# A change to a kernel

A Trainium2 kernel in Tile for eight cores. Each change is traced through the code before it is run; then its result is given, and at the end why.

## The inputs

From the reference program:

~~~python
D_MODEL = 1024
BATCH = 1
SEQ = 2048
DEPTH = 1
GRID_W = 64
CTX_LEN = 256
ROPE_THETA = 10000.0
Q_BLOCK = 128
EPS = 1e-6
MLA_HEADS = 6
MLA_NOPE = 64
MLA_ROPE = 32
MLA_V = 64
MLA_Q_RANK = 256
MLA_KV_RANK = 128
GQA_HEADS = 6
GQA_KV_HEADS = 2
GQA_HEAD_DIM = 64
CONV_WIDTH = 256
D_FF = 4 * D_MODEL
MLA_OUT = MLA_HEADS * MLA_V
GQA_OUT = GQA_HEADS * GQA_HEAD_DIM
MIX_WIDTH = MLA_OUT + GQA_OUT + CONV_WIDTH
GQA_KV_W = GQA_KV_HEADS * GQA_HEAD_DIM
KV_COLS = MLA_KV_RANK + MLA_ROPE + 2 * GQA_KV_W
Q_COLS = MLA_Q_RANK + GQA_HEADS * GQA_HEAD_DIM
IN_COLS = KV_COLS + Q_COLS + 3 * CONV_WIDTH
ALPHA = (2.0 * DEPTH) ** 0.25
BETA = (8.0 * DEPTH) ** -0.25
N_MOD = 6
kernel_name = "hybrid_mla_gqa_shortconv_dit_trunk"
_drawn_inputs = setup_float32
def setup_float32(seed: int = 0) -> dict:
    key = jax.random.key(0)
    ks = jax.random.split(key, 24)
    nrm = jax.random.normal
    f32 = jnp.float32
    d = D_MODEL
    return {
        "x": nrm(ks[0], (BATCH, SEQ, d), f32),
        "c": nrm(ks[1], (BATCH, d), f32),
        "ctx": nrm(ks[2], (BATCH, CTX_LEN, d), f32),
        "c_ctx": nrm(ks[3], (d,), f32),
        "w_ada": nrm(ks[4], (DEPTH, d, N_MOD * d), f32) * (0.5 * d ** -0.5),
        "b_ada": nrm(ks[5], (DEPTH, N_MOD * d), f32) * 0.01,
        "w_in": nrm(ks[6], (DEPTH, d, IN_COLS), f32) * d ** -0.5,
        "g_cq": 1.0 + 0.1 * nrm(ks[7], (DEPTH, MLA_Q_RANK), f32),
        "w_uq": nrm(ks[8], (DEPTH, MLA_Q_RANK, MLA_HEADS * (MLA_NOPE + MLA_ROPE)), f32) * MLA_Q_RANK ** -0.5,
        "g_ckv": 1.0 + 0.1 * nrm(ks[9], (DEPTH, MLA_KV_RANK), f32),
        "w_ukv": nrm(ks[10], (DEPTH, MLA_KV_RANK, MLA_HEADS * (MLA_NOPE + MLA_V)), f32) * MLA_KV_RANK ** -0.5,
        "g_qn": 1.0 + 0.1 * nrm(ks[11], (DEPTH, GQA_HEAD_DIM), f32),
        "g_kn": 1.0 + 0.1 * nrm(ks[12], (DEPTH, GQA_HEAD_DIM), f32),
        "w_conv": nrm(ks[13], (DEPTH, 3, CONV_WIDTH), f32) * 3.0 ** -0.5,
        "w_o": nrm(ks[14], (DEPTH, MIX_WIDTH, d), f32) * (BETA * MIX_WIDTH ** -0.5),
        "ln1_g": 1.0 + 0.1 * nrm(ks[15], (DEPTH, d), f32),
        "ln1_b": 0.02 * nrm(ks[16], (DEPTH, d), f32),
        "w_mlp1": nrm(ks[17], (DEPTH, d, D_FF), f32) * d ** -0.5,
        "w_mlp2": nrm(ks[18], (DEPTH, D_FF, d), f32) * (BETA * D_FF ** -0.5),
        "ln2_g": 1.0 + 0.1 * nrm(ks[19], (DEPTH, d), f32),
        "ln2_b": 0.02 * nrm(ks[20], (DEPTH, d), f32),
    }
def setup_float32(seed=0):
    import zlib
    import numpy as np
    out = dict(_drawn_inputs(seed))
    spreads = {}
    factors = {'ctx': 8.0,
     'c_ctx': 8.0,
     'b_ada': 6.302,
     'g_cq': 8.0,
     'w_uq': 7.373,
     'g_ckv': 8.0,
     'g_qn': 8.0,
     'g_kn': 8.0,
     'ln1_b': 2.875,
     'ln2_b': 2.957}
    for name, (base, spread) in spreads.items():
        noise = np.random.default_rng([zlib.crc32(name.encode()), seed]).standard_normal(out[name].shape)
        drawn = base * np.exp(spread * noise) if base else spread * noise
        out[name] = __import__('jax').numpy.asarray(drawn.astype(out[name].dtype))
    for name, factor in factors.items():
        out[name] = (out[name] * factor).astype(out[name].dtype)
    return out
def setup_inputs():
    return {k: jnp.asarray(v).astype(jnp.bfloat16) for k, v in setup_float32(0).items()}
~~~

## The kernel

This version passes the check below. Parts that the changes do not touch are left out, as marked.

~~~python
import numpy as np
import concourse.bass as bass
import concourse.tile as tile
from concourse import mybir
BF = mybir.dt.bfloat16
FH = mybir.dt.float16
F32 = mybir.dt.float32
ACT = mybir.ActivationFunctionType
ALU = mybir.AluOpType
AX = mybir.AxisListType
ALPHA = 2.0 ** 0.25
EPS = 1e-6
# ... lines 13 to 40 left out
def kernel(tc: tile.TileContext, ins: dict, outs: list) -> None:
# ... lines 42 to 53 left out
    with ExitStack() as es:
        cp = es.enter_context(tc.sbuf_pool(name="const", bufs=1))
        big = es.enter_context(tc.sbuf_pool(name="big", bufs=1))
        wk = es.enter_context(tc.sbuf_pool(name="wk", bufs=2))
        ps = es.enter_context(tc.psum_pool(name="ps", bufs=1))
        def S1(shape, dt=F32, name="s1"):
            return ps.tile(shape, dt, tag="s1", bufs=2, name=name)
        def S2(shape, dt=F32, name="s2"):
            return ps.tile(shape, dt, tag="s2", bufs=3, name=name)
        def PV(shape, dt=F32, name="pv"):
            return ps.tile(shape, dt, tag="pv", bufs=1, name=name)
# ... lines 65 to 71 left out
        VCMr = big.tile([32, 8, 390], FH, tag="VCMr", name="VCMr")
# ... lines 73 to 75 left out
        ccr = cp.tile([128, 2], BF, name="ccr")
        wada = big.tile([128, 6144], BF, tag="wada", name="wada")
        cstt = cp.tile([128, 2, 128], FH, name="cstt")
        ident = cstt[:, 0, :]
        swp = cstt[:, 1, :]
        xin = big.tile([128, 2, 1024], BF, tag="xin", name="xin")
        zin = big.tile([32, 1024], BF, tag="KTs", name="zin")
        winA = big.tile([128, 8, 1056], BF, tag="A1", name="winA")
        winB = big.tile([128, 8, 768], BF, tag="A2", name="winB")
        winv = ins["w_in"][0].rearrange("(j p) c -> p j c", p=128)
        prA = cp.tile([48, 128], BF, name="prA")
        prC = cp.tile([5, 128], BF, name="prC")
        prB = cp.tile([22, 128], BF, name="prB")
        rg = cp.tile([128, 2, 256], FH, name="rg")
        rm = cp.tile([96, 2, 256], FH, name="rm")
        wukv = cp.tile([128, 768], BF, name="wukv")
        wuq = cp.tile([128, 2, 576], BF, name="wuq")
# ... lines 93 to 98 left out
        nc.sync.dma_start(xin[:], ins["x"][0].rearrange("(t p) d -> p t d", p=128))
# ... lines 100 to 106 left out
        warm = cp.tile([128, 512], BF, name="warm")
        nc.vector.memset(warm[:], 1.0)
        epsc = cp.tile([128, 2], F32, name="epsc")
        nc.vector.memset(epsc[:, 0:1], EPS)
        nc.vector.memset(epsc[:, 1:2], EPS / ALPHA ** 2)
# ... lines 112 to 122 left out
        def send(k, dst, src, pat):
            return CC.remote_dma_broadcast_einops(dst, src, remote_sem=CC.sems[k], repeat=pat)
        def heat(n):
            w = PV([128, 512], name="wm")
            for _ in range(n):
                nc.tensor.matmul(w[:], lhsT=warm[:, 0:128], rhs=warm[:], start=True, stop=True)
        sc = cp.tile([128, 2], F32, name="sc")
        nc.scalar.activation(sc[:], ccr[:], ACT.Exp, scale=-1.0)
        nc.vector.tensor_scalar(sc[:], sc[:], 1.0, None, op0=ALU.add)
        nc.vector.reciprocal(sc[:], sc[:])
        sh = cp.tile([128, 2], FH, name="sh")
        nc.vector.tensor_tensor(sh[:], sc[:], ccr[:], op=ALU.mult)
        heat(5)
        adp = PV([128, 16, 2], name="adp")
        for t in range(16):
            nc.tensor.matmul(adp[:, t, :], lhsT=wada[:, t * 128:(t + 1) * 128], rhs=sh[:], start=True, stop=True)
        heat(3)
# ... lines 140 to 154 left out
        identb = cp.tile([128, 128], BF, name="identb")
        nc.vector.tensor_copy(identb[:], ident)
        PAD16 = 33632256.0
        KTs = big.tile([96, 6, 288], FH, tag="KTs2", name="KTs")
        KGs = big.tile([64, 2, 288], FH, tag="KGs", name="KGs")
        VGs = big.tile([128, 2, 2, 65], FH, tag="VGs", name="VGs")
        VMs = big.tile([128, 2, 6, 65], FH, tag="VMs", name="VMs")
        VCGs = big.tile([32, 2, 65], FH, tag="VCGs", name="VCGs")
        VCMs = big.tile([32, 6, 65], FH, tag="VCMs", name="VCMs")
        QT = big.tile([128, 6, 256], FH, tag="QT", name="QT")
        QG = big.tile([128, 6, 256], FH, tag="QG", name="QG")
        AM = [cp.tile([128, 2, 128], FH, name=f"AM{i}") for i in range(2)]
# ... lines 167 to 171 left out
        nc.vector.memset(QT[96:128], 0.0)
        for i in range(2):
            nc.vector.memset(AM[i][:], 0.0)
        def pad(e, K, r0):
            e.memset(K[r0:128].rearrange("p h c -> p (h c)").bitcast(F32), PAD16)
# ... lines 177 to 180 left out
        for q in range(2):
            tp = S1([128, 4, 256], BF, name="tp")
            tps.append(tp)
            for jj in range(4):
                j = q * 4 + jj
                for t in range(2):
                    nc.tensor.transpose(tp[:, jj, t * 128:(t + 1) * 128], xin[:, t, j * 128:(j + 1) * 128], identb[:])
        tpc = S2([128, 8, 32], BF, name="tpc")
        for j in range(8):
            nc.tensor.transpose(tpc[:, j, :], zin[:, j * 128:(j + 1) * 128], identb[0:32, 0:32])
        pps = PV([128, 64], BF, name="pps")
        nc.tensor.transpose(pps[:, 0:48], prA[:], identb[0:48, 0:48])
# ... lines 193 to 195 left out
        nc.vector.tensor_scalar(pT[:, 8:16], pT[:, 8:16], 1.0, None, op0=ALU.add)
        heat(7)
        ppc = PV([128, 64], BF, name="ppc")
        nc.tensor.transpose(ppc[:, 0:5], prC[:], identb[0:5, 0:5])
# ... lines 200 to 202 left out
        nc.vector.tensor_reduce(Mx[:].rearrange("p t c -> p (t c)"), M1[:].rearrange("p r f -> p f r"), AX.X, ALU.add)
        nc.vector.tensor_tensor(Mx[:], Mx[:], bT[:, 0:16].unsqueeze(2).to_broadcast([128, 16, 2]), op=ALU.add)
        uT = big.tile([128, 8, 288], FH, tag="uT", name="uT")
        ct = wk.tile([128, 8, 32], F32, tag="t1", name="ct")
        JO = [0, 4, 1, 5, 2, 6, 3, 7]
        for j in JO:
            tp = tps[j // 4]
            jj = j % 4
            if j < 4:
                nc.vector.tensor_scalar(uT[:, j, 0:256], tp[:, jj, :], Mx[:, 8 + j, 0:1], Mx[:, j, 0:1], op0=ALU.mult, op1=ALU.add)
            else:
                nc.scalar.activation(uT[:, j, 0:256], tp[:, jj, :], ACT.Identity, scale=Mx[:, 8 + j, 0:1], bias=Mx[:, j, 0:1])
            if j == 0:
                nc.vector.tensor_tensor(ct[:], tpc[:], Mx[:, 8:16, 1:2].to_broadcast([128, 8, 32]), op=ALU.mult)
                nc.vector.tensor_tensor(uT[:, :, 256:288], ct[:], Mx[:, 0:8, 1:2].to_broadcast([128, 8, 32]), op=ALU.add)
        def proj(ps_ap, c0, n, rows=288):
            for k, j in enumerate(JO):
                l = winA[:, j, c0:c0 + n] if c0 < 1056 else winB[:, j, c0 - 1056:c0 - 1056 + n]
                nc.tensor.matmul(ps_ap, lhsT=l, rhs=uT[:, j, 0:rows], start=(k == 0), stop=(k == 7))
        def square(pp, rows):
            sq = wk.tile([128, rows], F32, tag="sq", bufs=3, name="sq")
            nc.scalar.activation(sq[:], pp, ACT.Square)
            return sq
        def stat(sqs, onesm, rows, mk):
            st = mk([128, rows], name="st")
            for i, sq in enumerate(sqs):
                nc.tensor.matmul(st[:], lhsT=onesm, rhs=sq[:], start=(i == 0), stop=(i == len(sqs) - 1))
            return st
        def rstd(st, n, rows):
            r = wk.tile([128, rows], F32, tag="rstd", bufs=3, name="rstd")
            nc.scalar.activation(r[:], st[:], ACT.Ln, scale=1.0 / n, bias=epsc[:, 0:1])
            nc.scalar.activation(r[:], r[:], ACT.Exp, scale=-0.5)
            return r
        nc.vector.tensor_copy(pC[:], ppc[:, 0:5])
        nc.vector.tensor_scalar(gqs[:, 0:1], pC[:, 2:3], 0.125, None, op0=ALU.mult)
        nc.vector.tensor_scalar(gqs[:, 1:3], pC[:, 3:5], float(96 ** -0.5), None, op0=ALU.mult)
        gk = S2([128, 288], name="gk")
        proj(gk[:], 160, 128)
        sqg = square(gk[:], 288)
        vg = S1([128, 3, 128], name="vg")
        def vgt(t):
            nn = 128 if t < 2 else 32
            for j in range(8):
                nc.tensor.matmul(vg[0:nn, t, :], lhsT=uT[:, j, t * 128:t * 128 + nn], rhs=winA[:, j, 288:416], start=(j == 0), stop=(j == 7))
        def sendK(k, K, Ks):
            n1 = send(k, K[:, :, 0:2048].rearrange("p h (r c) -> p h r c", r=8), Ks[:, :, 0:256], "R p h f -> S p h R f")
            n2 = send(k, K[:, :, 2048:2304].rearrange("p h (r c) -> p h r c", r=8), Ks[:, :, 256:288], "R p h f -> S p h R f")
            CC.wait_inc(CC.sems[k], n1 + n2, acquire=[K])
        def sendV(k, V, Vs, VCr, VCs):
            n1 = send(k, V[:].rearrange("p r t c -> p r (t c)"), Vs[:].rearrange("p t h c -> p (t h c)"), "R p f -> S p R f")
            n2 = send(k, VCr[:], VCs[:].rearrange("p h c -> p (h c)"), "R p f -> S p R f")
            CC.wait_inc(CC.sems[k], n1 + n2, acquire=[V[:], VCr[:]])
        VCG = big.tile([128, 2, 130], FH, tag="VCG", name="VCG")
        VCM = big.tile([128, 2, 390], FH, tag="VCM", name="VCM")
        gqA = S1([128, 2, 512], name="gqA")
# ... lines 258 to 260 left out
        def gq_proj(jj):
            if jj == 2:
                gqp[2] = S2([128, 256], name="gq2")[:]
            proj(gqp[jj], 672 + jj * 128, 128, rows=256)
            sqq.append(square(gqp[jj], 256))
        gqn = [None] * 3
        rq_ = [None] * 3
        def gq_fin(jj, st):
            rq_[jj] = rstd(st, 64, 256)
        def gq_nrm(jj):
            gqn[jj] = wk.tile([128, 256], FH, tag="gqn", bufs=2, name="gqn")
            nc.vector.scalar_tensor_tensor(gqn[jj][:], gqp[jj], gqs[:, 0:1], rq_[jj][:], op0=ALU.mult, op1=ALU.mult)
        def gq_rope(jj):
            rq = S2([128, 256], name="rq")
            nc.tensor.matmul(rq[:], lhsT=swp, rhs=gqn[jj][:], start=True, stop=True)
            t1 = wk.tile([128, 256], F32, tag="t1", name="t1")
            t2 = wk.tile([128, 256], F32, tag="t2", name="t2")
            nc.gpsimd.tensor_tensor(t1[:], gqn[jj][:], rg[:, 0, :], op=ALU.mult)
            nc.vector.tensor_tensor(t2[:], rq[:], rg[:, 1, :], op=ALU.mult)
            for i in range(2):
                q = slice(i * 64, i * 64 + 64)
                nc.vector.tensor_tensor(QG[0:64, jj * 2 + i, :], t1[q], t2[q], op=ALU.add)
        gq_proj(0)
        stg = stat([sqg], bonesf[:], 288, PV)
        r_g = rstd(stg, 64, 288)
        gkn = wk.tile([128, 288], FH, tag="gkn", bufs=1, name="gkn")
        nc.vector.scalar_tensor_tensor(gkn[:], gk[:], pC[:, 1:2], r_g[:], op0=ALU.mult, op1=ALU.mult)
        vgt(0)
        st0 = stat([sqq[0]], bonesf[:], 256, S2)
        rot = PV([128, 256], name="rot")
        nc.tensor.matmul(rot[:], lhsT=swp, rhs=gkn[:, 0:256], start=True, stop=True)
        t1 = wk.tile([128, 256], F32, tag="t1", name="t1")
        t2 = wk.tile([128, 256], F32, tag="t2", name="t2")
        nc.vector.tensor_tensor(t1[:], gkn[:, 0:256], rg[:, 0, :], op=ALU.mult)
        for h in range(2):
            nc.scalar.copy(KGs[0:64, h, 256:288], gkn[h * 64:h * 64 + 64, 256:288])
        gq_fin(0, st0)
        gq_proj(1)
        nc.vector.tensor_tensor(t2[:], rot[:], rg[:, 1, :], op=ALU.mult)
        for h in range(2):
            q = slice(h * 64, h * 64 + 64)
            nc.vector.tensor_tensor(KGs[0:64, h, 0:256], t1[q], t2[q], op=ALU.add)
# ... lines 303 to 308 left out
        st1 = stat([sqq[1]], bonesf[:], 256, PV)
        nc.scalar.copy(VCGs[:, :, 0:64], vg[0:32, 2, :].rearrange("p (h c) -> p h c", h=2))
        gq_fin(1, st1)
        nc.scalar.copy(VGs[:, :, :, 0:64], vg[:, 0:2, :].rearrange("p t (h c) -> p t h c", h=2))
# ... lines 313 to 323 left out
        st2 = stat([sqq[2]], bonesf[:], 256, PV)
        gq_fin(2, st2)
        ck = S2([128, 288], name="ck")
        proj(ck[:], 0, 128)
        sqc = square(ck[:], 288)
        ckn = big.tile([128, 288], FH, tag="ckn", name="ckn")
        kps = wk.tile([96, 288], FH, tag="kps", bufs=1, name="kps")
        kpr = wk.tile([96, 288], FH, tag="kpr", bufs=1, name="kpr")
        wuv = wukv[:].rearrange("p (h c) -> p h c", c=128)[:, :, 64:128]
        cqn = big.tile([128, 2, 256], FH, tag="cqn", name="cqn")
        X = {}
        def m_stat():
            stc = stat([sqc], onesf[:], 288, PV)
            X["rc"] = rstd(stc, 128, 288)
        def m_kp():
            kp = S2([128, 288], name="kp")
            proj(kp[64:96, :], 128, 32)
            nc.scalar.copy(kps[64:96], kp[64:96, :])
        def m_ckn():
            nc.vector.scalar_tensor_tensor(ckn[:], ck[:], pC[:, 0:1], X["rc"][:], op0=ALU.mult, op1=ALU.mult)
        def m_kpr():
            rot2 = PV([128, 256], name="rot2")
            nc.tensor.matmul(rot2[64:96, :], lhsT=swp[64:96, 64:96], rhs=kps[64:96, 0:256], start=True, stop=True)
            u1 = wk.tile([96, 256], F32, tag="t1", name="u1")
            u2 = wk.tile([96, 256], F32, tag="t2", name="u2")
            nc.gpsimd.tensor_tensor(u1[64:96], kps[64:96, 0:256], rm[64:96, 0, :], op=ALU.mult)
            nc.vector.tensor_tensor(u2[64:96], rot2[64:96, :], rm[64:96, 1, :], op=ALU.mult)
            nc.vector.tensor_tensor(kpr[64:96, 0:256], u1[64:96], u2[64:96], op=ALU.add)
            nc.scalar.copy(kpr[64:96, 256:288], kps[64:96, 256:288])
        def m_kn(h):
            kn = S2([128, 288], name="kn")
            nc.tensor.matmul(kn[0:64, :], lhsT=wukv[:, h * 128:h * 128 + 64], rhs=ckn[:], start=True, stop=True)
            nc.scalar.copy(KTs[0:64, h, :], kn[0:64, :])
        def m_pe(i):
            nc.scalar.copy(KTs[64:96, 3 * i:3 * i + 3, :], kpr[64:96, :].unsqueeze(1).to_broadcast([32, 3, 288]))
            sendK(3 + 2 * i, KT2[i][0:96], KTs[:, 3 * i:3 * i + 3, :])
        def m_vp(t):
            nn = 128 if t < 2 else 32
            vp = S2([128, 6, 64], name="vp")
            nc.tensor.matmul(vp[0:nn], lhsT=ckn[:, t * 128:t * 128 + nn], rhs=wuv, start=True, stop=True)
            nc.scalar.copy(VMs[:, t, :, 0:64] if t < 2 else VCMs[:, :, 0:64], vp[0:nn])
# ... lines 365 to 368 left out
        def q_cq(i):
            cqp[i] = S2([128, 256], name="cq")[:]
            proj(cqp[i], 416 + i * 128, 128, rows=256)
            X["sq%d" % i] = square(cqp[i], 256)
        def q_stat():
            stq = stat([X["sq0"], X["sq1"]], onesf[:], 256, PV)
            X["rq"] = rstd(stq, 256, 256)
        def q_cqn():
            for i in range(2):
                nc.vector.scalar_tensor_tensor(cqn[:, i, :], cqp[i], gqs[:, 1 + i:2 + i], X["rq"][:], op0=ALU.mult, op1=ALU.mult)
        mixT = big.tile([128, 8, 256], FH, tag="mixT", name="mixT")
        prx = big.tile([128, 2, 258], FH, name="prx")
        pr = prx[:, :, 1:257]
        cbs = big.tile([128, 2, 256], FH, name="cbs")
        chs = [None, None]
        def conv_a(j):
            a = S2([128, 256], name="cva")
            proj(a[:], 1056 + j * 128, 128, rows=256)
            chs[j] = wk.tile([128, 256], F32, tag="sq", bufs=3, name="chs")
            nc.scalar.copy(chs[j][:], a[:])
        def conv_b(j):
            a = S2([128, 256], name="cvc")
            proj(a[:], 1568 + j * 128, 128, rows=256)
            nc.vector.tensor_tensor(pr[:, j, :], a[:], chs[j][:], op=ALU.mult)
        def conv_c(j):
            b = S2([128, 256], name="cvb")
            proj(b[:], 1312 + j * 128, 128, rows=256)
            nc.scalar.copy(cbs[:, j, :], b[:])
# ... lines 397 to 403 left out
        def ada2(q):
            if q == 0:
                ad2["p"] = S2([128, 32], name="adp2")
# ... lines 407 to 409 left out
            if q == 1:
                nc.scalar.copy(ad2["s"][:], ad2["p"][:])
                n = send(6, M2[:], ad2["s"][:], "R p f -> S p R f")
                CC.wait_inc(CC.sems[6], n, acquire=[M2[:]])
        def mq(h):
            qp = S2([128, 256], name="qp")
            for i in range(2):
                nc.tensor.matmul(qp[0:96, :], lhsT=wuq[:, i, h * 96:(h + 1) * 96], rhs=cqn[:, i, :], start=(i == 0), stop=(i == 1))
            nc.scalar.copy(QT[0:96, h, :], qp[0:96, :])
        def mq_rope(h):
            rq = S2([128, 256], name="rqm")
            nc.tensor.matmul(rq[64:96, :], lhsT=swp[64:96, 64:96], rhs=QT[64:96, h, :], start=True, stop=True)
            t1 = wk.tile([96, 256], F32, tag="t1", name="t1")
            t2 = wk.tile([96, 256], F32, tag="t2", name="t2")
            nc.gpsimd.tensor_tensor(t1[64:96], QT[64:96, h, :], rm[64:96, 0, :], op=ALU.mult)
            nc.vector.tensor_tensor(t2[64:96], rq[64:96, :], rm[64:96, 1, :], op=ALU.mult)
            nc.gpsimd.tensor_tensor(QT[64:96, h, :], t1[64:96], t2[64:96], op=ALU.add)
        W = {}
        def load(nm, tag, shape, src):
            W[nm] = big.tile(shape, BF, tag=tag, name=nm)
            nc.sync.dma_start(W[nm][:], src)
        pB = cp.tile([128, 22], F32, name="pB")
        def params2():
            pps2 = S2([128, 64], BF, name="pps2")
            nc.tensor.transpose(pps2[:, 0:22], prB[:], identb[0:22, 0:22])
            nc.scalar.copy(pB[:], pps2[:, 0:22])
        Mv = cp.tile([128, 32], F32, name="Mv")
        uA = cp.tile([128, 8], F32, name="uA")
        uB = cp.tile([128, 8], F32, name="uB")
        Mvh = cp.tile([128, 32], FH, name="Mvh")
        def mods():
            nc.vector.tensor_reduce(Mv[:], M2[:].rearrange("p r f -> p f r"), AX.X, ALU.add)
            nc.vector.tensor_tensor(Mv[:], Mv[:], pT[:, 16:48], op=ALU.add)
            nc.vector.tensor_copy(Mvh[:], Mv[:])
            t14 = cp.tile([128, 8], F32, name="t14")
            nc.vector.tensor_scalar(t14[:], Mv[:, 16:24], 1.0, None, op0=ALU.add)
            nc.vector.tensor_tensor(uA[:], t14[:], pB[:, 6:14], op=ALU.mult)
            nc.vector.tensor_tensor(uB[:], t14[:], pB[:, 14:22], op=ALU.mult)
            nc.vector.tensor_tensor(uB[:], uB[:], Mv[:, 8:16], op=ALU.add)
        rows = {}
        def bcrow(ci, nm, half, sc_):
            if half == 0:
                rows[nm] = big.tile([128, 1024], FH, tag=nm, name=nm)
            p = S2([128, 512], name="bcp")
            for j in range(4):
                jj = ci * 8 + half * 4 + j
                nc.tensor.matmul(p[:, j * 128:(j + 1) * 128], lhsT=Mvh[:, jj:jj + 1].to_broadcast([128, 128]), rhs=ident, start=True, stop=True)
            nc.scalar.activation(rows[nm][:, half * 512:(half + 1) * 512], p[:], ACT.Copy, scale=sc_)
        def conv_pool():
            nc.gpsimd.tensor_copy(prx[:, :, 0], HB[:, bass.ds(pidv, 1), 2:4].rearrange("p o c -> p (o c)"))
            nc.gpsimd.tensor_copy(prx[:, :, 257], HB[:, bass.ds(pidv + 2, 1), 0:2].rearrange("p o c -> p (o c)"))
            for j in range(2):
                acc = wk.tile([128, 256], F32, tag="t1", name="acc")
                tmp = wk.tile([128, 256], F32, tag="t2", name="tmp")
                nc.gpsimd.tensor_scalar(acc[:], prx[:, j, 0:256], pB[:, j:j + 1], None, op0=ALU.mult)
                for w in range(1, 3):
                    nc.gpsimd.tensor_scalar(tmp[:], prx[:, j, w:w + 256], pB[:, 2 * w + j:2 * w + j + 1], None, op0=ALU.mult)
                    nc.gpsimd.tensor_tensor(acc[:], acc[:], tmp[:], op=ALU.add)
                nc.gpsimd.tensor_tensor(mixT[:, 6 + j, :], acc[:], cbs[:, j, :], op=ALU.mult)
        def fold(eng, w, a, row):
            eng.tensor_tensor(w[:, a, :].bitcast(FH), w[:, a, :], rows[row][:], op=ALU.mult)
        def load_early():
            load("wo", "A2", [128, 8, 1024], ins["w_o"][0].rearrange("(j p) c -> p j c", p=128))
        def load_ln():
            W["lnr"] = big.tile([128, 4, 1024], BF, tag="VCMr", name="lnr")
            for i, nm in enumerate(["ln1_g", "ln1_b", "ln2_g", "ln2_b"]):
                nc.sync.dma_start(W["lnr"][:, i, :], ins[nm][0].partition_broadcast(128))
            for i in range(2):
                nc.gpsimd.tensor_scalar(W["lnr"][:, i, :].bitcast(FH), W["lnr"][:, i, :], ALPHA, None, op0=ALU.mult)
        T = {}
        def at(step, f, *args):
            T.setdefault(step, []).append((f, args))
        at(0, mq, 4)
        at(1, mq, 5)
        for h in range(6):
            at(2 + 3 * h, mq_rope, h)
        at(0, load, "w1q0", "A1", [128, 8, 1024], w1v[:, :, 0:1024])
        at(3, conv_a, 1)
        at(5, conv_b, 1)
        at(7, conv_c, 1)
        at(9, halo)
        at(10, load_early)
        at(11, params2)
        at(19, ada2, 0)
        at(21, ada2, 1)
        at(22, ccs.close)
        at(22, load, "w2x", "wada", [128, 6, 1024], w2v[:, 0:6, :])
        at(23, conv_pool)
        at(38, mods)
        for half in range(2):
            at(39 + 2 * half, bcrow, 0, "m2", half, 1.0 / ALPHA)
            at(43 + 2 * half, bcrow, 3, "m5", half, 1.0)
        for j in range(8):
            at(47, lambda j=j: fold(nc.gpsimd, W["wo"], j, "m2"))
        for j in range(6):
            at(48, lambda j=j: fold(nc.gpsimd, W["w2x"], j, "m5"))
        at(56, load, "w2k", "KG", [128, 4, 1024], w2v[:, 6:10, :])
        at(57, load_ln)
        for j in range(4):
            at(58, lambda j=j: fold(nc.gpsimd, W["w2k"], j, "m5"))
        at(85, load, "w1q1", "B1", [128, 8, 1024], w1v[:, :, 1024:2048])
        O = big.tile([128, 2, 768], FH, tag="uT", name="O")
        order = list(range(6, 12)) + list(range(6))
        def hd(h):
            if h >= 6:
                g = h - 6
                return QG, g, KG, g // 3, 64, VG, VCG, g // 3
            return QT, h, KT2[h // 3], h % 3, 96, VM, VCM, h
        mxs = {}
        dq = []
        def p1_chunk(n):
            idx, c6 = divmod(n, 6)
            if idx >= 12:
                return
            Q, qi, K, ki, kd, _, _, _ = hd(order[idx])
            t, c = divmod(c6, 3)
            if c6 == 0:
                mxs[idx] = wk.tile([128, 2, 3], F32, tag="mx", bufs=3, name="mx")
            mx = mxs[idx]
            s = S1([128, 1024], name="s")
            l = Q[:, qi, t * 128:(t + 1) * 128]
# ... lines 531 to 537 stand in the diff
                nc.vector.tensor_scalar(A[:, :, kd], nm[:], 0.0625, None, op0=ALU.mult)
                nc.vector.scalar_tensor_tensor(A[:, :, kd + 1], nm[:], 0.0625, A[:, :, kd], op0=ALU.mult, op1=ALU.subtract)
            elif dq:
                dq.pop(0)()
        def p1_fin(idx):
            if idx >= 12:
                return
            Q, qi, K, ki, kd, _, _, _ = hd(order[idx])
            A = AM[0 if kd == 64 else 1]
            mt = S2([128, 2, 128], name="mt")
# ... lines 548 to 554 stand in the diff
            h = order[idx]
            _, _, _, _, _, V, VC, vi = hd(h)
            if g == 0:
                pvs[idx] = PV([128, 2, 65], name="pv")
            pv = pvs[idx]
            P = Ps[idx]
            for e in range(2):
                kt = 2 * g + e
                v = V[:, kt // 2, kt % 2, vi * 65:vi * 65 + 65] if kt < 16 else VC[:, kt - 16, vi * 65:vi * 65 + 65]
                for t in range(2):
                    nc.tensor.matmul(pv[:, t, :], lhsT=P[:, kt, t * 128:(t + 1) * 128], rhs=v, start=(kt == 0 and t == 0), stop=(kt == 17), skip_group_check=True)
            if g == 8:
                pe = wk.tile([128, 2, 65], F32, tag="pe", name="pe")
                nc.scalar.copy(pe[:], pv[:])
                rc = wk.tile([128, 2], F32, tag="rc", name="rc")
                dq.append(lambda: nc.vector.reciprocal(rc[:], pe[:, :, 64]))
                def onorm():
                    for t in range(2):
                        nc.vector.tensor_scalar(O[:, t, h * 64:h * 64 + 64], pe[:, t, 0:64], rc[:, t:t + 1], None, op0=ALU.mult)
                dq.append(onorm)
        def tail_pair(j):
            tp = S2([128, 256], FH, name="tpo")
# ... lines 577 to 582 stand in the diff
                1: [lambda: gq_rope(2), lambda: q_cq(0)],
                2: [m_ckn, m_kpr, lambda: q_cq(1)],
                3: [lambda: m_kn(0), q_stat, lambda: m_kn(1)],
                4: [lambda: m_kn(2), lambda: m_pe(0), q_cqn, lambda: m_vp(0), lambda: m_vp(1)],
                5: [lambda: m_vp(2), m_v, lambda: conv_a(0)],
                6: [lambda: m_kn(3), lambda: m_kn(4), lambda: m_kn(5), lambda: m_pe(1)],
                7: [lambda: p1_fin(0), lambda: conv_b(0), lambda: mq(0), lambda: mq(1)],
                8: [lambda: conv_c(0), lambda: mq(2), lambda: mq(3)],
            }
            for n in range(LEAD):
                p1_chunk(n)
                for f in PRO.get(n, ()):
# ... lines 595 to 605 stand in the diff
                        Ps[idx] = big.tile([128, 18, 256], FH, tag="P", bufs=2, name="P")
                    s = S2([128, 2, 256], name="sT")
                    for e in range(2):
# ... lines 609 to 715 stand in the diff
                load("w2c", "B1", [128, 6, 1024], w2v[:, 26:32, :])
                w2m += [(W["w2c"], a) for a in range(6)]
            if f >= 11:
                fold(nc.vector, *w2m[f - 1], "m5")
        fold(nc.vector, *w2m[31], "m5")
        OUTs = big.tile([128, 2, 1024], BF, tag="mixT", name="OUTs")
        OUTr = [big.tile([128, 8, 1024], BF, tag=g, name="OUTr") for g in ("C", "B2")]
        zf = big.tile([128, 1024], FH, tag="xin", name="zf")
        for t in range(2):
            y = S1([128, 1024], name="y2")
            st = wk.tile([128, 2, 6], F32, tag="bst", name="bst")
# ... lines 727 to 743 stand in the diff
            ov = out[0].rearrange("(r t p) d -> t p r d", t=2, p=128)
            nc.sync.dma_start(ov[t][0:64], OUTr[t][0:64])
            nc.scalar.dma_start(ov[t][64:128], OUTr[t][64:128])
        man.close()
~~~

## The check

Each version is built for the chip and then run in the instruction-level simulator with its race detector on. The run must end, and the outputs must be finite and agree with the reference within bounds. A version can fail by a data race, a semaphore race, a deadlock, NaN or inf, wrong values, a read of memory that it has not written, or a refusal by the build. The simulator fills memory that was never written with NaN and refuses most reads of bytes that still belong to an earlier tile. Tile gives a tile its slot at its first write; tiles of one tag take their slots in the order in which the code first writes them, while other ready work may be reordered; a deadlock over slots is found when the kernel is built.

## Change 1, to the kernel above

~~~diff
--- before.py
+++ after.py
@@ -531,7 +531,13 @@
             nc.tensor.matmul(s[:, 0:512], lhsT=l, rhs=K[:, ki, c * 768:c * 768 + 512], start=True, stop=True)
             nc.tensor.matmul(s[:, 512:768], lhsT=l, rhs=K[:, ki, c * 768 + 512:c * 768 + 768], start=True, stop=True)
             nc.vector.tensor_reduce(mx[:, t, c:c + 1], s[:, 0:768], AX.X, ALU.max)
-            if c6 == 5:
+            if idx == 11 and c == 2:
+                A = AM[t]
+                nm = wk.tile([128, 2], F32, tag="nm", bufs=3, name="nm")
+                nc.vector.tensor_reduce(nm[:, 0:1], mx[:, t, :], AX.X, ALU.max, negate=True)
+                nc.vector.tensor_scalar(A[:, t, 96:97], nm[:, 0:1], 0.0625, None, op0=ALU.mult)
+                nc.vector.scalar_tensor_tensor(A[:, t, 97:98], nm[:, 0:1], 0.0625, A[:, t, 96:97], op0=ALU.mult, op1=ALU.subtract)
+            elif c6 == 5:
                 A = AM[0 if kd == 64 else 1]
                 nm = wk.tile([128, 2], F32, tag="nm", bufs=3, name="nm")
                 nc.vector.tensor_reduce(nm[:], mx[:], AX.X, ALU.max, negate=True)
@@ -548,7 +554,12 @@
             for t in range(2):
                 nc.tensor.matmul(mt[:, t, :], lhsT=A[:, t, :], rhs=ident, start=True, stop=True)
             nc.scalar.copy(Q[kd:kd + 2, qi, :], mt[kd:kd + 2].rearrange("p t c -> p (t c)"))
+        def p1_fin11(t):
+            mt = S2([128, 128], name="mt")
+            nc.tensor.matmul(mt[:], lhsT=AM[t][:, t, :], rhs=ident, start=True, stop=True)
+            nc.scalar.copy(QT[96:98, order[11], t * 128:(t + 1) * 128], mt[96:98, :])
         LEAD = 9
+        NS = 8
         Ps = {}
         pvs = {}
         def pv_group(idx, g):
@@ -577,6 +588,94 @@
             for t in range(2):
                 nc.tensor.transpose(tp[:, t * 128:(t + 1) * 128], O[:, t, j * 128:(j + 1) * 128], ident)
             nc.scalar.copy(mixT[:, j, :], tp[:])
+        jorder = [6, 7, 3, 4, 5, 0, 1, 2]
+        X["u2T"] = big.tile([128, 8, 256], FH, tag="KTs2", name="u2T")
+        ys = []
+        mvs = [wk.tile([128, 4], F32, tag="bmv", name="bmv") for t in range(2)]
+        zns = [big.tile([128, 1024], FH, tag="zn%d" % t, name="zn") for t in range(2)]
+        def y_new(t):
+            ys.append(S1([128, 1024], name="y"))
+        def y_part(t, c, k):
+            cs_ = slice(c * 512, (c + 1) * 512)
+            if k == 0:
+                nc.tensor.matmul(ys[t][:, cs_], lhsT=identb[:], rhs=xin[:, t, cs_], start=True, stop=False)
+            else:
+                j = jorder[k - 1]
+                nc.tensor.matmul(ys[t][:, cs_], lhsT=mixT[:, j, t * 128:(t + 1) * 128], rhs=W["wo"][:, j, cs_].bitcast(FH), start=False, stop=(k == 8))
+        def stats(y, mv, st, ec):
+            nc.vector.bn_aggr(mv[:, 0:2], st[:])
+            nc.scalar.activation(mv[:, 2:3], mv[:, 1:2], ACT.Ln, bias=epsc[:, ec:ec + 1])
+            nc.scalar.activation(mv[:, 3:4], mv[:, 2:3], ACT.Exp, scale=-0.5)
+        def norm_v(t):
+            for c in range(2):
+                cs_ = slice(c * 512, (c + 1) * 512)
+                nc.vector.tensor_scalar(zns[t][:, cs_], ys[t][:, cs_], mvs[t][:, 0:1], mvs[t][:, 3:4], op0=ALU.subtract, op1=ALU.mult)
+        def norm(t, y, mv, dst):
+            nc.vector.scalar_tensor_tensor(mv[:, 2:3], mv[:, 0:1], -1.0, mv[:, 3:4], op0=ALU.mult, op1=ALU.mult)
+            nc.vector.tensor_scalar(dst[0], y[:, 0:512], mv[:, 0:1], mv[:, 3:4], op0=ALU.subtract, op1=ALU.mult)
+            nc.scalar.activation(dst[1], y[:, 512:1024], ACT.Identity, scale=mv[:, 3:4], bias=mv[:, 2:3])
+        def ustage(t):
+            q = slice(t * 128, (t + 1) * 128)
+            for half in range(2):
+                tp = S2([128, 4, 128], FH, name="tpu")
+                for jj in range(4):
+                    j = half * 4 + jj
+                    nc.tensor.transpose(tp[:, jj, :], zns[t][:, j * 128:(j + 1) * 128], ident)
+                for jj in range(4):
+                    j = half * 4 + jj
+                    if half:
+                        nc.scalar.activation(X["u2T"][:, j, q], tp[:, jj, :], ACT.Identity, scale=uA[:, j:j + 1], bias=uB[:, j:j + 1])
+                    else:
+                        nc.vector.tensor_scalar(X["u2T"][:, j, q], tp[:, jj, :], uA[:, j:j + 1], uB[:, j:j + 1], op0=ALU.mult, op1=ALU.add)
+        def axrow(t):
+            nc.gpsimd.tensor_tensor(X["ax1"][:, t, :], zns[t][:], W["lnr"][:, 0, :].bitcast(FH), op=ALU.mult)
+            nc.gpsimd.tensor_tensor(X["ax1"][:, t, :], X["ax1"][:, t, :], W["lnr"][:, 1, :].bitcast(FH), op=ALU.add)
+        def mlp1(f, q0, qn):
+            wt = W["w1q%d" % (f // 8)]
+            fo = (f % 8) * 128
+            hp = S2([128, 256], name="hp")
+            for j in range(8):
+                nc.tensor.matmul(hp[:, 0:qn], lhsT=wt[:, j, fo:fo + 128], rhs=X["u2T"][:, j, q0:q0 + qn], start=(j == 0), stop=(j == 7))
+            rl = wk.tile([128, 256], BF, tag="rl", bufs=3, name="rl")
+            nc.scalar.activation(rl[:, 0:qn], hp[:, 0:qn], ACT.Relu)
+            nc.vector.tensor_tensor(X["rT"][f // 16][:, f % 16, q0:q0 + qn], rl[:, 0:qn], rl[:, 0:qn], op=ALU.mult)
+        def bns(t):
+            st = wk.tile([128, 2, 6], F32, tag="bst", name="bst")
+            for c in range(2):
+                nc.vector.bn_stats(st[:, c, :], ys[t][:, c * 512:(c + 1) * 512])
+            return st
+        TS = [(t, i, list(range(4 * g, min(4 * g + 4, 18)))) for t in range(2) for i in (10, 11) for g in range(5)]
+        def tail_step(n):
+            if n >= len(TS):
+                return
+            t, i, kts = TS[n]
+            Q, qi, K, ki, kd, _, _, _ = hd(order[i])
+            if t == 0 and kts[0] == 0:
+                Ps[i] = big.tile([128, 18, 256], FH, tag="P", bufs=2, name="P")
+            s = S2([128, 4, 128], name="sT")
+            for e, kt in enumerate(kts):
+                nc.tensor.matmul(s[:, e, :], lhsT=K[:, ki, kt * 128:(kt + 1) * 128], rhs=Q[:, qi, t * 128:(t + 1) * 128], start=True, stop=True)
+            nc.scalar.activation(Ps[i][:, kts[0]:kts[-1] + 1, t * 128:(t + 1) * 128], s[:, 0:len(kts), :], ACT.Exp)
+        def tail_pv(n):
+            if n < 0 or n >= len(TS):
+                return
+            t, i, kts = TS[n]
+            h = order[i]
+            _, _, _, _, _, V, VC, vi = hd(h)
+            if kts[0] == 0:
+                pvs[i] = PV([128, 65], name="pv")
+            pv = pvs[i]
+            for kt in kts:
+                v = V[:, kt // 2, kt % 2, vi * 65:vi * 65 + 65] if kt < 16 else VC[:, kt - 16, vi * 65:vi * 65 + 65]
+                nc.tensor.matmul(pv[:], lhsT=Ps[i][:, kt, t * 128:(t + 1) * 128], rhs=v, start=(kt == 0), stop=(kt == 17))
+            if kts[-1] == 17:
+                rc = wk.tile([128, 2], F32, tag="rc", name="rc")
+                nc.vector.reciprocal(rc[:, 0:1], pv[:, 64:65])
+                nc.vector.tensor_scalar(O[:, t, h * 64:h * 64 + 64], pv[:, 0:64], rc[:, 0:1], None, op0=ALU.mult)
+        def tail_tile(j, t):
+            tp = S2([128, 128], FH, name="tpo")
+            nc.tensor.transpose(tp[:], O[:, t, j * 128:(j + 1) * 128], ident)
+            nc.vector.tensor_copy(mixT[:, j, t * 128:(t + 1) * 128], tp[:])
         if True:
             PRO = {
                 0: [lambda: gq_nrm(2), m_kp, m_stat],
@@ -595,11 +694,11 @@
                     f()
             done = LEAD
             pend = []
-            for step in range(12 * 9 + 2):
+            for step in range(10 * 9 + 2):
                 idx, g = divmod(step, 9)
                 for f, args in T.get(step, ()):
                     f(*args)
-                if idx < 12:
+                if idx < 10:
                     h = order[idx]
                     Q, qi, K, ki, kd, _, _, _ = hd(h)
                     if g == 0:
@@ -609,107 +708,93 @@
                         kt = 2 * g + e
                         nc.tensor.matmul(s[:, e, :], lhsT=K[:, ki, kt * 128:(kt + 1) * 128], rhs=Q[:, qi, :], start=True, stop=True)
                     nc.scalar.activation(Ps[idx][:, 2 * g:2 * g + 2, :], s[:], ACT.Exp)
-                    tgt = LEAD + ((step + 1) * 6) // 9
-                    while done < tgt:
-                        p1_chunk(done)
-                        done += 1
-                        if done % 6 == 0:
-                            pend.append((done // 6 - 1, step + 3))
-                    while pend and pend[0][1] <= step:
-                        p1_fin(pend.pop(0)[0])
+                else:
+                    tail_step(g)
+                tgt = min(69, LEAD + ((step + 1) * 6) // 9) if idx < 10 else 70 + g
+                while done < tgt:
+                    p1_chunk(done)
+                    done += 1
+                    if done % 6 == 0:
+                        pend.append((done // 6 - 1, step + 3))
+                while pend and pend[0][1] <= step:
+                    p1_fin(pend.pop(0)[0])
                 if step >= 2:
                     pidx, pg = divmod(step - 2, 9)
                     pv_group(pidx, pg)
-                if done >= 72 and dq:
-                    dq.pop(0)()
-                if g == 7 and idx >= 2 and idx % 2 == 0 and idx <= 12:
+                if g == 7 and idx >= 2 and idx % 2 == 0:
                     hh = order[idx - 2]
                     tail_pair(hh // 2)
-            while dq:
-                dq.pop(0)()
-            tail_pair(order[10] // 2)
-        lnr = W["lnr"]
-        lnrh = lnr[:, 0:2, :].bitcast(FH)
-        wof = W["wo"][:].bitcast(FH)
+            assert not pend, pend
+            yq = [(t, c, k) for t in range(2) for k in range(8) for c in range(2)]
+            for n in range(2, 22):
+                tail_step(n)
+                if n == 2:
+                    p1_chunk(71)
+                elif n == 3:
+                    y_new(0)
+                    while dq:
+                        dq.pop(0)()
+                if n == 3:
+                    p1_fin11(0)
+                if n == 6:
+                    p1_fin11(1)
+                tail_pv(n - 2)
+                if n == 4:
+                    y_new(1)
+                if n >= 4:
+                    for _ in range(2):
+                        if yq and (yq[0][0] == 0 or n >= 14):
+                            y_part(*yq.pop(0))
+                if n == 6:
+                    tail_pair(order[8] // 2)
+                if n == 13:
+                    tail_tile(2, 0)
+                if n == 14:
+                    y_part(0, 0, 8)
+                    y_part(0, 1, 8)
+                    st0 = bns(0)
+                    nc.vector.bn_aggr(mvs[0][:, 0:2], st0[:])
+                if n == 17:
+                    nc.scalar.activation(mvs[0][:, 2:3], mvs[0][:, 1:2], ACT.Ln, bias=epsc[:, 1:2])
+                    nc.scalar.activation(mvs[0][:, 3:4], mvs[0][:, 2:3], ACT.Exp, scale=-0.5)
+                    norm_v(0)
+            while yq:
+                y_part(*yq.pop(0))
         load("w1q2", "C", [128, 8, 1024], w1v[:, :, 2048:3072])
         load("w1q3", "B2", [128, 8, 1024], w1v[:, :, 3072:4096])
-        u2T = big.tile([128, 8, 256], FH, tag="uT", name="u2T")
-        ax1 = big.tile([128, 2, 1024], FH, tag="QT", name="ax1")
-        jorder = [6, 7, 3, 4, 5, 0, 1, 2]
-        ys = []
-        mvs = [wk.tile([128, 4], F32, tag="bmv", name="bmv") for t in range(2)]
-        zns = [big.tile([128, 1024], FH, tag="zn%d" % t, name="zn") for t in range(2)]
-        def y_mm(t):
-            y = S1([128, 1024], name="y")
-            ys.append(y)
-            for c in range(2):
-                cs_ = slice(c * 512, (c + 1) * 512)
-                nc.tensor.matmul(y[:, cs_], lhsT=identb[:], rhs=xin[:, t, cs_], start=True, stop=False)
-                for k, j in enumerate(jorder):
-                    nc.tensor.matmul(y[:, cs_], lhsT=mixT[:, j, t * 128:(t + 1) * 128], rhs=wof[:, j, cs_], start=False, stop=(k == 7))
-        def stats(y, mv, st, ec):
-            nc.vector.bn_aggr(mv[:, 0:2], st[:])
-            nc.scalar.activation(mv[:, 2:3], mv[:, 1:2], ACT.Ln, bias=epsc[:, ec:ec + 1])
-            nc.scalar.activation(mv[:, 3:4], mv[:, 2:3], ACT.Exp, scale=-0.5)
-        def norm(t, y, mv, dst):
-            nc.vector.scalar_tensor_tensor(mv[:, 2:3], mv[:, 0:1], -1.0, mv[:, 3:4], op0=ALU.mult, op1=ALU.mult)
-            nc.vector.tensor_scalar(dst[0], y[:, 0:512], mv[:, 0:1], mv[:, 3:4], op0=ALU.subtract, op1=ALU.mult)
-            nc.scalar.activation(dst[1], y[:, 512:1024], ACT.Identity, scale=mv[:, 3:4], bias=mv[:, 2:3])
-        def ustage(t):
-            q = slice(t * 128, (t + 1) * 128)
-            for half in range(2):
-                tp = S2([128, 4, 128], FH, name="tpu")
-                for jj in range(4):
-                    j = half * 4 + jj
-                    nc.tensor.transpose(tp[:, jj, :], zns[t][:, j * 128:(j + 1) * 128], ident)
-                for jj in range(4):
-                    j = half * 4 + jj
-                    if half:
-                        nc.scalar.activation(u2T[:, j, q], tp[:, jj, :], ACT.Identity, scale=uA[:, j:j + 1], bias=uB[:, j:j + 1])
-                    else:
-                        nc.vector.tensor_scalar(u2T[:, j, q], tp[:, jj, :], uA[:, j:j + 1], uB[:, j:j + 1], op0=ALU.mult, op1=ALU.add)
-        def axrow(t):
-            nc.gpsimd.tensor_tensor(ax1[:, t, :], zns[t][:], lnrh[:, 0, :], op=ALU.mult)
-            nc.gpsimd.tensor_tensor(ax1[:, t, :], ax1[:, t, :], lnrh[:, 1, :], op=ALU.add)
-        rT = [big.tile([128, 16, 256], BF, tag="P", bufs=2, name="rT") for _ in range(2)]
-        w1q = [W["w1q%d" % i] for i in range(4)]
-        def mlp1(f, q0, qn):
-            wt = w1q[f // 8]
-            fo = (f % 8) * 128
-            hp = S2([128, 256], name="hp")
-            for j in range(8):
-                nc.tensor.matmul(hp[:, 0:qn], lhsT=wt[:, j, fo:fo + 128], rhs=u2T[:, j, q0:q0 + qn], start=(j == 0), stop=(j == 7))
-            rl = wk.tile([128, 256], BF, tag="rl", bufs=3, name="rl")
-            nc.scalar.activation(rl[:, 0:qn], hp[:, 0:qn], ACT.Relu)
-            nc.vector.tensor_tensor(rT[f // 16][:, f % 16, q0:q0 + qn], rl[:, 0:qn], rl[:, 0:qn], op=ALU.mult)
-        def bns(t):
-            st = wk.tile([128, 2, 6], F32, tag="bst", name="bst")
-            for c in range(2):
-                nc.vector.bn_stats(st[:, c, :], ys[t][:, c * 512:(c + 1) * 512])
-            return st
-        y_mm(0)
-        st0 = bns(0)
-        y_mm(1)
-        heat(6)
-        stats(ys[0], mvs[0], st0, 1)
-        st1 = bns(1)
-        norm(0, ys[0], mvs[0], (zns[0][:, 0:512], zns[0][:, 512:1024]))
-        stats(ys[1], mvs[1], st1, 1)
+        X["ax1"] = big.tile([128, 2, 1024], FH, tag="QT", name="ax1")
+        X["rT"] = [big.tile([128, 16, 256], BF, tag="P", bufs=2, name="rT") for _ in range(2)]
         ustage(0)
         axrow(0)
-        norm(1, ys[1], mvs[1], (zns[1][:, 0:512], zns[1][:, 512:1024]))
-        for f in range(6):
+        tail_tile(2, 1)
+        y_part(1, 0, 8)
+        y_part(1, 1, 8)
+        st1 = wk.tile([128, 2, 6], F32, tag="bst", name="bst")
+        nc.vector.bn_stats(st1[:, 0, :], ys[1][:, 0:512])
+        mlp1(0, 0, 128)
+        nc.vector.bn_stats(st1[:, 1, :], ys[1][:, 512:1024])
+        nc.vector.bn_aggr(mvs[1][:, 0:2], st1[:])
+        mlp1(1, 0, 128)
+        mlp1(2, 0, 128)
+        nc.scalar.activation(mvs[1][:, 2:3], mvs[1][:, 1:2], ACT.Ln, bias=epsc[:, 1:2])
+        nc.scalar.activation(mvs[1][:, 3:4], mvs[1][:, 2:3], ACT.Exp, scale=-0.5)
+        mlp1(3, 0, 128)
+        nc.vector.scalar_tensor_tensor(mvs[1][:, 2:3], mvs[1][:, 0:1], -1.0, mvs[1][:, 3:4], op0=ALU.mult, op1=ALU.mult)
+        nc.vector.tensor_scalar(zns[1][:, 0:512], ys[1][:, 0:512], mvs[1][:, 0:1], mvs[1][:, 3:4], op0=ALU.subtract, op1=ALU.mult)
+        mlp1(4, 0, 128)
+        nc.scalar.activation(zns[1][:, 512:1024], ys[1][:, 512:1024], ACT.Identity, scale=mvs[1][:, 3:4], bias=mvs[1][:, 2:3])
+        for f in range(5, NS):
             mlp1(f, 0, 128)
         ustage(1)
         axrow(1)
-        for f in range(6):
+        for f in range(NS):
             mlp1(f, 128, 128)
         w2m = [(W["w2x"], a) for a in range(6)] + [(W["w2k"], a) for a in range(4)]
         load("w2a", "A2", [128, 8, 1024], w2v[:, 10:18, :])
         w2m += [(W["w2a"], a) for a in range(8)]
-        for f in range(6, 32):
+        for f in range(NS, 32):
             mlp1(f, 0, 256)
-            if f == 8:
+            if f == NS:
                 load("w2b", "A1", [128, 8, 1024], w2v[:, 18:26, :])
                 w2m += [(W["w2b"], a) for a in range(8)]
             if f == 16:
@@ -727,17 +812,17 @@
             mv = wk.tile([128, 4], F32, tag="bmv", name="bmv")
             for c in range(2):
                 cs_ = slice(c * 512, (c + 1) * 512)
-                nc.tensor.matmul(y[:, cs_], lhsT=ident, rhs=ax1[:, t, cs_], start=True, stop=False)
+                nc.tensor.matmul(y[:, cs_], lhsT=ident, rhs=X["ax1"][:, t, cs_], start=True, stop=False)
                 for f in range(32):
                     tl, a = w2m[f]
-                    nc.tensor.matmul(y[:, cs_], lhsT=rT[f // 16][:, f % 16, t * 128:(t + 1) * 128], rhs=tl[:, a, cs_].bitcast(FH), start=False, stop=(f == 31))
+                    nc.tensor.matmul(y[:, cs_], lhsT=X["rT"][f // 16][:, f % 16, t * 128:(t + 1) * 128], rhs=tl[:, a, cs_].bitcast(FH), start=False, stop=(f == 31))
                 nc.vector.bn_stats(st[:, c, :], y[:, cs_])
             stats(y, mv, st, 0)
             norm(t, y, mv, (zf[:, 0:512], zf[:, 512:1024]))
             for c in range(2):
                 cs_ = slice(c * 512, (c + 1) * 512)
-                nc.vector.tensor_tensor(zf[:, cs_], zf[:, cs_], lnr[:, 2, cs_], op=ALU.mult)
-                nc.vector.tensor_tensor(OUTs[:, t, cs_], zf[:, cs_], lnr[:, 3, cs_], op=ALU.add)
+                nc.vector.tensor_tensor(zf[:, cs_], zf[:, cs_], W["lnr"][:, 2, cs_], op=ALU.mult)
+                nc.vector.tensor_tensor(OUTs[:, t, cs_], zf[:, cs_], W["lnr"][:, 3, cs_], op=ALU.add)
             with tc.collective(replica_groups=RG, shared_outs=[OUTr[t][:]], sems=1) as cl:
                 inc = cl.remote_dma_broadcast_einops(OUTr[t][:], OUTs[:, t, :], remote_sem=cl.sems[0], repeat="R p f -> S p R f")
                 cl.wait_inc(cl.sems[0], inc, acquire=[OUTr[t][:]])
~~~

### Trace

1. The diff, hunk by hunk.
   - `p1_chunk`: for `idx == 11 and c == 2`, `AM[t]` columns 96:98 are written per row tile, using `nm` and `mx`.
   - `p1_fin11(t)` is new: an S2 tile `mt` and `QT[96:98, 5, ...]`. `NS = 8` is new.
   - The helper block moves up. `u2T` goes from tag "uT" to "KTs2". `mvs` and `zns` are declared early. `tail_step`, `tail_pv` (PV, tag P), `tail_tile` (S2) and `y_part` (S1) are new.
   - The main loop goes from 110 steps to 92. Heads idx 10 and 11 move to a 20-entry list `TS`, and `tgt` is capped.
   - The post-loop `n` = 2..21 interleaves scores, PV, `y` parts and the first normalisation. `heat(6)` and `y_mm` go, and `mlp1` is interleaved with the second normalisation.
   - `mlp1` splits at 8 instead of 6, and the condition of the `w2b` load is now written `f == NS`. Names become `X["ax1"]`, `X["rT"]` and `W["lnr"]`.

2. Chunk counts. For idx < 10, `min(69, LEAD + ((step + 1) * 6) // 9)` gives 66 at step 85 (516//9 = 57), 68 at step 88 and 69 at step 89. Steps 90 and 91 have idx 10 and g 0 and 1, so `70 + g` gives 70 and 71. Chunks 0..70 run in the loop, and `p1_chunk(71)` runs at n = 2, so all 72 run once. The last `T` key is 85, below 92, so no scheduled load is lost.

3. Is `pend` empty at `assert not pend, pend`? `done` = 66 at step 85 queues (10, 88), and step 88 pops it. 72 is never reached by `done`, so nothing is queued for idx 11. The assertion holds.

4. Can the split use of `AM` spoil another head? Chunk 68 (t 0, c 2) writes `AM[0][:, 0, 96:98]` at step 89. The GQA heads used `AM[0]` last at idx 5. Chunk 71 writes `AM[1][:, 1, 96:98]` after `p1_fin(10)` read `AM[1]` at step 88. In `p1_fin11`, `lhsT=AM[t][:, t, :]` against `ident` gives `mt[m, n] = AM[n, m]`. Rows 96:98 are therefore the new columns, and stale columns 64 and 65 land only in rows not copied. Both tiles were memset whole, so no byte is unwritten. `nm[:, 1]` is unwritten and unread.

5. Does `QT[96:98, order[11], ...]` disturb the max pass, which needs those rows zero? `p1_fin11(0)` at n = 3 writes columns 0:128. Chunks 66..68, which read them, are issued earlier, and 69..71 read 128:256. `p1_fin11(1)` at n = 6 follows chunk 71. Score readers: `TS[5]` (t 0, idx 11) at n = 5 and `TS[15]` (t 1) at n = 15, both after their writes. Idx 10 starts at step 90, after `p1_fin(10)` at 88. K's padding value 33632256.0 is 0x4C004C00, two fp16 sixteens, which undoes the 0.0625 pair. The maths is unchanged.

6. `TS` trips: entries 0–4 are (t 0, idx 10), 5–9 (t 0, idx 11), 10–14 (t 1, idx 10), 15–19 (t 1, idx 11). Key tiles per entry are 0–3, ..., 16–17, which covers 18. `tail_step(0)` and `(1)` run at steps 90 and 91, and 2..19 in the post-loop. `tail_pv(n - 2)` covers 0..19, each two calls after its scores. `s` is 4·128·4 = 2048 bytes, one bank. Each `start=True` clears bits and not data, as the Trainium skill's PSUM page states, and each slice is one complete matmul. Only `s[:, 0:len(kts), :]` is read, so the unwritten half of the last `s` stays unread.

7. Tag P, two slots. `Ps[10]` is first written at step 90; `Ps[8]` was read last by `pv_group(8, 8)` at step 82. `Ps[11]` is first written at n = 5; `Ps[9]` was read last at step 91. The `rT` tiles are written after all `tail_pv`. No wait runs backwards.

8. Tag pv, one slot: idx 9's `pv` is copied to `pe` at step 91. The next `pv` comes at `tail_pv(0)`, n = 2, then every five calls, each drained by the reciprocal and the scaling into `O`. Both are VectorE with one PSUM tensor input and, for the scaling, an SBUF scalar, which is legal.

9. Does `O` receive heads 2 and 3 before `tail_pair(order[8] // 2)`? `order[8]` = 2, so j = 1. Idx 9's two closures enter `dq` at step 91; `p1_chunk(71)` takes the new branch and pops none. `while dq` at n = 3 drains all, and `tail_pair` comes at n = 6. The loop's own `tail_pair` calls at idx 2, 4, 6, 8 give j = 3, 4, 5, 0. Heads 4 and 5 form j = 2, left to `tail_tile(2, t)`.

10. `y` accumulation. `yq` runs t 0 for n = 4..11, two entries per trip: n = 4 is k 0 (xin), n = 10 is j = 0, n = 11 is j = 1. Mix 1 was written at n = 6. `tail_tile(2, 0)` at n = 13 follows `tail_pv(9)` at n = 11, and n = 14 issues k = 8 with `stop=(k == 8)`. For t 1, 16 entries fill n = 14..21 exactly. Its k = 8 follows `tail_tile(2, 1)`, which follows `tail_pv(19)` at n = 21. The two c halves are separate banks, so neither `start=True` clears the other.

11. S1 slots: chunk 71's `s` is the last before `ys[0]` (first write n = 4) and `ys[1]` (n = 14). Nothing else takes S1 until `y2`, after both are normalised. `bns(0)` reads `ys[0]`'s banks while PE writes `ys[1]`'s, so there is no shared bank.

12. Would `u2T` in "KTs2" overwrite `KTs` while it is sent? The `tile()` call precedes `m_kn` and `m_pe`, but the slot is given at first write, in `ustage(0)`. That is long after the sends and `ccs.close` at step 22. Leaving "uT" keeps `u2T`'s first write from waiting for `O`, which is still read by `tail_tile(2, 1)` after `ustage(0)`. The tag grows from 3456 to 4096 bytes; the total cannot be formed from the printed lines.

13. Does `ax1` in tag "QT" come too early? `axrow(0)` follows the last `tail_step`, so every `QT` read precedes it. The loads into "C" and "B2" also come after all attention reads.

14. First normalisation: `bn_aggr` at n = 14, Ln and Exp at n = 17, `norm_v(0)` writes all 1024 columns of `zns[0]` before `ustage(0)`. For t 1, column 2 is rewritten as −mean·rstd after Exp has read the log, and ScalarE uses it as bias. Both halves of `zns[1]` are written before `ustage(1)`.

15. MLP: f 0..7 are computed for columns 0:128 (0–4 inline, then `range(5, NS)`), then 128:256, then 8..31 whole. f 0..7 all lie in `w1q0`. `load("w2b", "A1", ...)` at f = 8 follows its last reader. `wo` in A2 is read last by `y_part(1, 1, 8)`, before `w2a`. Folding from f = 11 uses `w2m[10]`; `w2m[18]` is needed at f = 19 and appended at f = 8.

16. Weighing. Counts, slot orders and first writes close; in program order every slot is free before its next tile, so no cycle over slots appears. The riskiest new access is `u2T` written while `O` is still live, closed by `tag="KTs2"`. Next is the per-tile write of `QT[96:98]`, closed by chunk 68 preceding n = 3. The residual doubt is space for 640 bytes. The forecast is a pass.

Verdict before the run: it passes the check (chance of passing: 88 in 100).

### Result

The version passed the check.

## Why change 1 passed

A near version read memory that it had not written, or went out of bounds:

~~~text
concourse.bass_interp.WorkerFailure: Worker process crashed during simulation: 1 (exit code 1), 2 (exit code 1), 3 (exit code 1), 4 (exit code 1), 5 (exit code 1), 6 (exit code 1), 7 (exit code 1), 8 (exit code 1)
Worker 1 raised RuntimeError: Attempt to read data for sbuf tensor mx_1962 (id: 180) accessed memory that's potentially conflicting with
- mx_1613 (line 527, id: 164)
(The other workers' errors are in this exception's `raised`, and on stderr.)
~~~

From that version to this one:

~~~diff
--- before.py
+++ after.py
@@ -711,5 +711,5 @@
                 else:
                     tail_step(g)
-                tgt = min(69, LEAD + ((step + 1) * 6) // 9) if idx < 10 else 69 + g
+                tgt = min(69, LEAD + ((step + 1) * 6) // 9) if idx < 10 else 70 + g
                 while done < tgt:
                     p1_chunk(done)
@@ -729,8 +729,10 @@
             for n in range(2, 22):
                 tail_step(n)
-                if n < 3:
-                    p1_chunk(69 + n)
+                if n == 2:
+                    p1_chunk(71)
                 elif n == 3:
                     y_new(0)
+                    while dq:
+                        dq.pop(0)()
                 if n == 3:
                     p1_fin11(0)
@@ -768,11 +770,19 @@
         y_part(1, 0, 8)
         y_part(1, 1, 8)
-        st1 = bns(1)
+        st1 = wk.tile([128, 2, 6], F32, tag="bst", name="bst")
+        nc.vector.bn_stats(st1[:, 0, :], ys[1][:, 0:512])
+        mlp1(0, 0, 128)
+        nc.vector.bn_stats(st1[:, 1, :], ys[1][:, 512:1024])
         nc.vector.bn_aggr(mvs[1][:, 0:2], st1[:])
-        mlp1(0, 0, 128)
+        mlp1(1, 0, 128)
+        mlp1(2, 0, 128)
         nc.scalar.activation(mvs[1][:, 2:3], mvs[1][:, 1:2], ACT.Ln, bias=epsc[:, 1:2])
         nc.scalar.activation(mvs[1][:, 3:4], mvs[1][:, 2:3], ACT.Exp, scale=-0.5)
-        norm(1, ys[1], mvs[1], (zns[1][:, 0:512], zns[1][:, 512:1024]))
-        for f in range(1, NS):
+        mlp1(3, 0, 128)
+        nc.vector.scalar_tensor_tensor(mvs[1][:, 2:3], mvs[1][:, 0:1], -1.0, mvs[1][:, 3:4], op0=ALU.mult, op1=ALU.mult)
+        nc.vector.tensor_scalar(zns[1][:, 0:512], ys[1][:, 0:512], mvs[1][:, 0:1], mvs[1][:, 3:4], op0=ALU.subtract, op1=ALU.mult)
+        mlp1(4, 0, 128)
+        nc.scalar.activation(zns[1][:, 512:1024], ys[1][:, 512:1024], ACT.Identity, scale=mvs[1][:, 3:4], bias=mvs[1][:, 2:3])
+        for f in range(5, NS):
             mlp1(f, 0, 128)
         ustage(1)
~~~

The place most easily broken is the hand-over of the last maximum chunks from the loop to the post-loop. `tgt` gives 69 at step 89, then `70 + g` gives 70 and 71 at steps 90 and 91, so chunks 9 to 70 run in the loop, after chunks 0 to 8 in `for n in range(LEAD)`, and `p1_chunk(71)` at n = 2 completes the 72. Chunk 71 reduces `mx[:, t, :]` for t = 1, so chunks 69, 70 and 71 must have filled its three columns.

The near version used `69 + g`: chunk 69 ran at step 91, and `p1_chunk(69 + n)` under `n < 3` ran only chunk 71. Chunk 70 (t 1, c 1) was skipped, so `mx[:, 1, 1]` had no write. The reduction of chunk 71 then read bytes of an earlier "mx" tile. The message names the pair, `mx_1962` against `mx_1613`; the tag has `bufs=3`. The deciding rule, that such a read is refused, is the check's.

The same edit closes a second gap. The closures that idx 9 queues at step 91 have no later pop in the near version, since chunk 71 takes the new branch; `while dq` at n = 3 now writes head 3's part of `O` before `tail_pair(order[8] // 2)` at n = 6. That fault alone was not run.

On a chip. No chip run of this version is shown, and a pass in the simulator leaves that open.

The trace in hindsight. The forecast was right. Step 2 decided it, counting chunks 0 to 70 as run by the end of the loop and 71 after it; step 9 closed the other gap, the queue drained at n = 3 before `tail_pair` at n = 6. One wording of step 2 is off: chunks 0 to 8 run in `for n in range(LEAD)` before the step loop, which runs only 9 to 70; its total of 72 stands. Step 12 left the space sum open because the total is not printed; the growth of 640 bytes is right (4096 less 3456), and the build shows that it fits. Step 12 also rests on the sends of `KTs` having ended before `u2T`'s first write, and step 13 on the earlier holders of "C" and "B2", both partly in left-out lines; the pass supports them in the simulator only.

To carry over. When a change splits a counted loop between a schedule and a hand-written tail, list every index each part runs, and check that each column a reduction reads and each queued closure a later read needs has been run.
